# A change to a kernel

A Trainium2 kernel in raw Bass. Each change is traced through the code before it is run; then its result is given, and at the end why.

## The inputs

From the reference program:

~~~python
D_MODEL = 1024
BATCH = 1
SEQ = 1024
DEPTH = 2
HEAD_DIM = 64
A_HEADS = D_MODEL // 4 // HEAD_DIM
A_WIDTH = A_HEADS * HEAD_DIM
B_HEADS = D_MODEL // 2 // (2 * HEAD_DIM)
B_QK = B_HEADS * 2 * HEAD_DIM
B_V = B_HEADS * 2 * HEAD_DIM
C_WIDTH = D_MODEL // 4
MIX_WIDTH = A_WIDTH + B_V + C_WIDTH
IN_COLS = 3 * A_WIDTH + 2 * B_QK + B_V + 3 * C_WIDTH
SPLITS = (A_WIDTH, 2 * A_WIDTH, 3 * A_WIDTH,
          3 * A_WIDTH + B_QK, 3 * A_WIDTH + 2 * B_QK, 3 * A_WIDTH + 2 * B_QK + B_V,
          3 * A_WIDTH + 2 * B_QK + B_V + C_WIDTH, 3 * A_WIDTH + 2 * B_QK + B_V + 2 * C_WIDTH)
DILATED_PATTERNS = ((128, 1), (512, 4), (2048, 16))
Q_BLOCK = 128
CONV_WIDTH = 3
D_FF = ((8 * D_MODEL // 3 + 127) // 128) * 128
ROPE_THETA = 500000.0
ROPE_FRACTION = 4
NORM_EPS = 1e-6
SUBLN_EPS = 1e-5
kernel_name = "hybrid_dilated_diffattn_shortconv_block"
_drawn_inputs = setup_inputs
def setup_inputs(seed: int = 0) -> dict:
    key = jax.random.key(seed)
    ks = jax.random.split(key, 16)
    def nrm(k, shape, scale):
        return jax.random.normal(k, shape, jnp.float32) * scale
    return {
        "x": nrm(ks[0], (BATCH, SEQ, D_MODEL), 1.0),
        "positions": jnp.tile(jnp.arange(SEQ, dtype=jnp.int32)[None, :], (BATCH, 1)),
        "norm_mix_g": 1.0 + nrm(ks[1], (DEPTH, D_MODEL), 0.05),
        "w_in": nrm(ks[2], (DEPTH, D_MODEL, IN_COLS), D_MODEL ** -0.5),
        "lambda_q1": nrm(ks[3], (DEPTH, HEAD_DIM), 0.1),
        "lambda_k1": nrm(ks[4], (DEPTH, HEAD_DIM), 0.1),
        "lambda_q2": nrm(ks[5], (DEPTH, HEAD_DIM), 0.1),
        "lambda_k2": nrm(ks[6], (DEPTH, HEAD_DIM), 0.1),
        "subln_g": 1.0 + nrm(ks[7], (DEPTH, 2 * HEAD_DIM), 0.05),
        "conv_mix_w": nrm(ks[8], (DEPTH, CONV_WIDTH, C_WIDTH), CONV_WIDTH ** -0.5),
        "w_out": nrm(ks[9], (DEPTH, MIX_WIDTH, D_MODEL), MIX_WIDTH ** -0.5),
        "norm_ffn_g": 1.0 + nrm(ks[10], (DEPTH, D_MODEL), 0.05),
        "w_up": nrm(ks[11], (DEPTH, D_MODEL, 2 * D_FF), D_MODEL ** -0.5),
        "conv_ffn_w": nrm(ks[12], (DEPTH, CONV_WIDTH, D_FF), CONV_WIDTH ** -0.5),
        "w_down": nrm(ks[13], (DEPTH, D_FF, D_MODEL), D_FF ** -0.5),
        "final_g": 1.0 + nrm(ks[14], (D_MODEL,), 0.05),
    }
def setup_inputs(seed=0):
    import zlib
    import numpy as np
    out = dict(_drawn_inputs(seed))
    spreads = {}
    factors = {}
    for name, (base, spread) in spreads.items():
        noise = np.random.default_rng([zlib.crc32(name.encode()), seed]).standard_normal(out[name].shape)
        drawn = base * np.exp(spread * noise) if base else spread * noise
        out[name] = __import__('jax').numpy.asarray(drawn.astype(out[name].dtype))
    for name, factor in factors.items():
        out[name] = (out[name] * factor).astype(out[name].dtype)
    return out
~~~

## The kernel

This version passes the check below. Parts that the changes do not touch are left out, as marked.

~~~python
import math
from contextlib import ExitStack
import numpy as np
import concourse.bass as bass
import concourse.mybir as mybir
P = 128
D_MODEL = 1024
SEQ = 1024
DEPTH = 2
HEAD_DIM = 64
A_UNITS = D_MODEL // 4 // P
B_UNITS = D_MODEL // 2 // P
# ... lines 13 to 15 left out
KT = D_MODEL // P
QB = SEQ // P
HALF = 512
TAPS = 3
# ... lines 20 to 25 stand in the diff
MIX_UNITS = A_UNITS + B_UNITS + C_UNITS
# ... lines 27 to 32 stand in the diff
V_CONV_MIX = 2 * KT
V_CONV_FFN = V_CONV_MIX + TAPS * C_UNITS
V_SUBLN = V_CONV_FFN + TAPS * F_TILES
# ... lines 36 to 38 left out
V_NEG_LAM = V_ONE_LESS + 1
V_SUBLN_SCALED = V_NEG_LAM + 1
NV = V_SUBLN_SCALED + 1
TWO_PI = 2 * math.pi
# ... lines 43 to 45 left out
ROUNDER = 1.5 * 2 ** 23
SIN_END = 3.1415925
class Seen:
# ... lines 49 to 52 left out
        return self.count[semaphore]
    def settle(self, engine):
        for semaphore, n in self.count.items():
# ... lines 56 to 62 stand in the diff
    with ctx:
        def sbuf(name, shape, dtype=f32):
            return ctx.enter_context(nc.sbuf_tensor(name, shape, dtype))
        def sem(name):
            return ctx.enter_context(nc.semaphore(name))
        h = sbuf("h", [P, KT, SEQ])
        x_hi = sbuf("x_hi", [P, KT, SEQ], f32r)
        x_lo = sbuf("x_lo", [P, KT, SEQ], f32r)
        stage = sbuf("stage", [P, W_SLOTS, D_MODEL])
        w_hi = sbuf("w_hi", [P, W_SLOTS, D_MODEL], f32r)
        w_lo = sbuf("w_lo", [P, W_SLOTS, D_MODEL], f32r)
        mix_hi = sbuf("mix_hi", [P, SEQ], f32r)
        mix_lo = sbuf("mix_lo", [P, SEQ], f32r)
        q_cur, k_cur = sbuf("q_cur", [P, SEQ]), sbuf("k_cur", [P, SEQ])
        v_cur = sbuf("v_cur", [P, QB, P])
        q_next, k_next = sbuf("q_next", [P, SEQ]), sbuf("k_next", [P, SEQ])
        v_next = sbuf("v_next", [P, SEQ])
        shuffled = sbuf("shuffled", [P, SEQ])
        prob = sbuf("prob", [P, 2, 2, SEQ])
        prob_t = sbuf("prob_t", [P, 2, HALF])
        heads = sbuf("heads", [P, QB, P])
        square = sbuf("square", [P, P])
        rstd_all = sbuf("rstd_all", [P, SEQ])
        padded = sbuf("padded", [P, TAPS - 1 + SEQ])
        cos_t, sin_t = sbuf("cos_t", [P, SEQ]), sbuf("sin_t", [P, SEQ])
        eye, ones = sbuf("eye", [P, P]), sbuf("ones", [P, P])
# ... lines 89 to 96 stand in the diff
        neg_top = sbuf("neg_top", [P, 2, 2])
        total, share = sbuf("total", [P, 2, 2]), sbuf("share", [P, 2, 2])
# ... lines 99 to 125 stand in the diff
        spread_done = sem("spread_done")
        rstd_ready = sem("rstd_ready")
        cur_ready = sem("cur_ready")
        next_ready, next_free = sem("next_ready"), sem("next_free")
        v_ready, v_turned = sem("v_ready"), sem("v_turned")
        v_kept = sem("v_kept")
        score_done, score_free = sem("score_done"), sem("score_free")
        top_ready, exp_done = sem("top_ready"), sem("exp_done")
        prob_ready, prob_free = sem("prob_ready"), sem("prob_free")
        turned_done, turned_out = sem("turned_done"), sem("turned_out")
        head_done, head_free = sem("head_done"), sem("head_free")
        head_sums_ready = sem("head_sums_ready")
        heads_ready = sem("heads_ready")
        heads_turned = sem("heads_turned")
# ... lines 140 to 146 stand in the diff
        block = ctx.enter_context(nc.Block())
# ... lines 148 to 157 stand in the diff
                    sp.wait_ge(stage_free, seen(stage_free))
                    sp.dma_start(stage[:, s, :], rounds[bass.ds(r, 1), s, :, :].rearrange("o p n -> (o p) n"))\
                      .then_inc(stage_full[s], 16)
                seen.settle(sp)
            for m in range(KT):
                sp.wait_ge(out_ready, m + 1)
                sp.dma_start(out_t[m * P:(m + 1) * P, :], h[:, m, :]).then_inc(out_done, 16)
            sp.wait_ge(out_done, 16 * KT)
        @block.gpsimd
        def _(pool):
            seen = Seen()
            pool.sem_inc(stage_free, W_SLOTS)
            with pool.Fori(0, TILES // W_SLOTS):
                for s in range(W_SLOTS):
                    pool.wait_ge(stage_full[s], seen(stage_full[s], 16))
                    pool.wait_ge(w_free, seen(w_free))
                    pool.tensor_copy(w_hi[:, s, :], stage[:, s, :]).then_inc(pool_seq, 1)
# ... lines 175 to 178 left out
                    pool.sem_inc(w_ready, 1)
                    pool.sem_inc(stage_free, 1)
                seen.settle(pool)
        @block.tensor
        def _(pe):
            seen = Seen()
            slot = [0]
            def next_slot():
                s = slot[0]
                slot[0] = (s + 1) % W_SLOTS
                return s
            def three_pass(out, slices, moving, start, stop):
                (s, w), (hi, lo) = slices, moving
# ... lines 192 to 214 stand in the diff
                pe.wait_ge(w_ready, seen(w_ready))
                pe.wait_ge(mix_ready, seen(mix_ready))
                for m in range(KT):
                    pe.wait_ge(down_free, seen(down_free))
                    for n in range(2):
                        t = slice(n * HALF, (n + 1) * HALF)
                        begun, ended = three_pass(bank(DOWN + 2 * (m % pairs) + n), (s, slice(m * P, (m + 1) * P)),
                                                  (mix_hi[:, t], mix_lo[:, t]), True, True)
# ... lines 223 to 248 stand in the diff
                pe.wait_ge(score_free, seen(score_free))
                keys = (i + 1) * P
                rows = slice(HEAD_DIM * j, HEAD_DIM * (j + 1))
                for n in range(0, keys, HALF):
                    wide = min(HALF, keys - n)
                    last = pe.matmul(ps[:, SCORE + 2 * j + n // HALF, 0:wide], q_cur[rows, i * P:(i + 1) * P],
                                     k_cur[rows, n:n + wide], start=True, stop=True)
                last.then_inc(score_done, 1)
            def turn(source, blocks):
                for b in range(blocks):
                    last = pe.transpose(ps[:, TURNED, b * P:(b + 1) * P], source[:, b * P:(b + 1) * P], eye[:, :])
                last.then_inc(turned_done, 1)
# ... lines 261 to 266 left out
            def end_attend(i, dilated):
                todo = groups(i, dilated)
                pe.wait_ge(head_free, seen(head_free))
                for n, (j, b0, blocks) in enumerate(todo):
# ... lines 271 to 276 left out
                    for b in range(b0, b0 + blocks):
                        dims = slice(HEAD_DIM * j, HEAD_DIM * (j + 1)) if dilated else slice(0, P)
                        last = pe.matmul(ps[:, HEAD, dims], prob_t[:, n % 2, (b - b0) * P:(b - b0 + 1) * P],
                                         v_cur[:, b, dims], start=b == 0, stop=b == i)
                last.then_inc(head_done, 1)
            def turn_v():
                pe.wait_ge(v_ready, seen(v_ready))
                for b in range(QB):
                    last = pe.transpose(ps[:, TURNED + b // 4, (b % 4) * P:(b % 4 + 1) * P],
                                        v_next[:, b * P:(b + 1) * P], eye[:, :])
                last.then_inc(v_turned, 1)
            def turn_heads():
                pe.wait_ge(heads_ready, seen(heads_ready))
                for b in range(QB):
                    last = pe.transpose(ps[:, SCORE + b // 4, (b % 4) * P:(b % 4 + 1) * P], heads[:, b, :], eye[:, :])
                last.then_inc(heads_turned, 1)
            def unit(dilated):
                for i in range(QB):
# ... lines 295 to 305 left out
                    if i:
                        end_attend(i - 1, dilated)
                start_attend(QB - 1, dilated)
                end_attend(QB - 1, dilated)
                s = next_slot()
                project_half(s, 0)
# ... lines 312 to 325 stand in the diff
                    unit(True)
                    seen.settle(pe)
                with pe.Fori(0, B_UNITS - 1):
# ... lines 329 to 331 left out
                for _ in range(3):
                    project()
                down()
                down(last=True)
# ... lines 336 to 342 stand in the diff
                    for _ in range(2):
                        project()
                        project()
                        down()
# ... lines 347 to 366 stand in the diff
            def keep_turned(out):
                act.wait_ge(turned_done, seen(turned_done))
                act.activation(out, ps[:, TURNED, 0:out.shape[-1]], ACT.Copy).then_inc(turned_out, 1)
            def keep_v():
                act.wait_ge(v_turned, seen(v_turned))
                act.activation(v_cur[:, :, :].rearrange("p b d -> p (b d)"), bank(TURNED, 2), ACT.Copy)\
                   .then_inc(v_kept, 1)
            def keep_next():
                for new, cur in ((q_next, q_cur), (k_next, k_cur)):
                    act.wait_ge(next_ready, seen(next_ready))
                    act.activation(cur[:, :], new[:, :], ACT.Copy).then_inc(act_seq, 1)
                    act.wait_ge(act_seq, seen(act_seq))
                act.sem_inc(cur_ready, 1)
                act.sem_inc(next_free, 1)
            def keep_head(i, dilated):
                act.wait_ge(head_done, seen(head_done))
                if dilated:
                    for j in range(2):
                        dims = slice(HEAD_DIM * j, HEAD_DIM * (j + 1))
                        act.activation(heads[:, i, dims], ps[:, HEAD, dims], ACT.Copy, scale=share[:, i % 2, j:j + 1])\
                           .then_inc(act_seq, 1)
                        act.wait_ge(act_seq, seen(act_seq))
                else:
                    act.activation(heads[:, i, :], ps[:, HEAD, 0:P], ACT.Copy).then_inc(act_seq, 1)
                    act.wait_ge(act_seq, seen(act_seq))
                    act.activation(square[:, :], ps[:, HEAD, 0:P], ACT.Square, accum_out=head_sums[:, i:i + 1])\
                       .then_inc(act_seq, 1)
                    act.wait_ge(act_seq, seen(act_seq))
                act.sem_inc(head_free, 1)
# ... lines 396 to 401 left out
            def keep_hi(source):
                act.wait_ge(value_ready, seen(value_ready))
                act.activation(mix_hi[:, :], source, ACT.Copy).then_inc(hi_ready, 1)
            def unit(dilated, next_attends=True):
# ... lines 406 to 408 left out
                for i in range(QB):
                    sizes = [min(4, i + 1 - b) for _ in range(2 if dilated else 1) for b in range(0, i + 1, 4)]
                    for n in range(max(2, len(sizes))):
                        if n < len(sizes):
                            keep_turned(prob_t[:, n % 2, 0:sizes[n] * P])
                        if n < 2 and i + 1 < QB:
                            exps(i + 1, 1 - n, dilated)
                    act.wait_ge(turned_done, seen.count[turned_done]).then_inc(prob_free, 1)
                    keep_head(i, dilated)
                act.sem_inc(heads_ready if dilated else head_sums_ready, 1)
# ... lines 419 to 426 stand in the diff
            def hidden(f):
                conv_center(k_next[:, :], taps[:, TAPS * (f % 2) + 2:TAPS * (f % 2) + 3])
                act.wait_ge(conv_ready, seen(conv_ready))
# ... lines 430 to 443 stand in the diff
            with act.Fori(0, DEPTH):
                keep_rstd()
                keep_next()
# ... lines 447 to 451 left out
                    unit(False)
                    seen.settle(act)
                unit(False, next_attends=False)
# ... lines 455 to 462 stand in the diff
                seen.settle(act)
                with act.Fori(0, (F_TILES - 2) // 2):
# ... lines 465 to 489 stand in the diff
                   .then_inc(dve_seq, 1)
# ... lines 491 to 502 stand in the diff
                dve.wait_ge(dve_seq, seen(dve_seq))
                dve.tensor_scalar(y.bitcast(i32), mean.bitcast(i32), 1, None, ALU.arith_shift_right)\
                   .then_inc(dve_seq, 1)
                dve.wait_ge(dve_seq, seen(dve_seq))
                dve.tensor_scalar(y.bitcast(i32), y.bitcast(i32), -1.0, float(0x5F3759DF), ALU.mult, ALU.add)\
                   .then_inc(dve_seq, 1)
                dve.wait_ge(dve_seq, seen(dve_seq))
                for _ in range(3):
                    dve.scalar_tensor_tensor(t, y, -0.5, y, ALU.mult, ALU.mult).then_inc(dve_seq, 1)
                    dve.wait_ge(dve_seq, seen(dve_seq))
                    dve.tensor_tensor(t, t, mean, ALU.mult).then_inc(dve_seq, 1)
                    dve.wait_ge(dve_seq, seen(dve_seq))
                    dve.scalar_tensor_tensor(y, t, 1.5, y, ALU.add, ALU.mult).then_inc(dve_seq, 1)
                    dve.wait_ge(dve_seq, seen(dve_seq))
                return y
            def start_norm():
# ... lines 519 to 524 left out
                dve.sem_inc(diag_ready, 1)
                dve.wait_ge(rstd_ready, seen(rstd_ready))
            def rotate(x):
                swap = [p ^ (ROPE_DIMS // 2) for p in range(32)]
                dve.stream_shuffle(shuffled[:, :], x[:, :], swap).then_inc(dve_seq, 1)
                dve.wait_ge(dve_seq, seen(dve_seq))
                dve.tensor_tensor(shuffled[:, :], shuffled[:, :], sin_t[:, :], ALU.mult).then_inc(dve_seq, 1)
                dve.wait_ge(dve_seq, seen(dve_seq))
                dve.tensor_tensor(x[:, :], x[:, :], cos_t[:, :], ALU.mult).then_inc(dve_seq, 1)
                dve.wait_ge(dve_seq, seen(dve_seq))
                dve.tensor_tensor(x[:, :], x[:, :], shuffled[:, :], ALU.add).then_inc(dve_seq, 1)
                dve.wait_ge(dve_seq, seen(dve_seq))
                dve.sem_inc(next_ready, 1)
            def tops(i, dilated):
# ... lines 539 to 541 left out
                for j in (1, 0):
# ... lines 543 to 548 left out
                    dve.sem_inc(top_ready, 1)
                    if i < QB - 1:
                        dve.sem_inc(score_free, 1)
            def weigh(i):
                keys, at = (i + 1) * P, i % 2
                for j in (1, 0):
# ... lines 555 to 563 left out
                    dve.sem_inc(prob_ready, 1)
            def subtract(i):
# ... lines 566 to 575 left out
                dve.scalar_tensor_tensor(p0, p0, share[:, at, 0:1], p1, ALU.mult, ALU.add).then_inc(dve_seq, 1)
                dve.wait_ge(dve_seq, seen(dve_seq))
                dve.sem_inc(prob_ready, 1)
            def keep_lo(source, gain=1.0):
                dve.wait_ge(hi_ready, seen(hi_ready))
                dve.scalar_tensor_tensor(mix_lo[:, :], source, gain, mix_hi[:, :].bitcast(f32),
                                         ALU.mult, ALU.subtract).then_inc(dve_seq, 1)
                dve.wait_ge(dve_seq, seen(dve_seq))
                dve.sem_inc(mix_ready, 1)
            def unit(dilated, next_attends=True):
# ... lines 586 to 598 left out
                if not dilated:
# ... lines 600 to 605 left out
                    dve.sem_inc(heads_ready, 1)
# ... lines 607 to 614 left out
                if next_attends:
                    dve.sem_inc(v_ready, 1)
                    dve.sem_inc(score_free, 2)
            def conv_taps(out, tap):
                dve.wait_ge(gate_used, seen(gate_used))
                for back in (1, 2):
# ... lines 621 to 634 stand in the diff
                dve.wait_ge(silu_done, seen(silu_done))
                dve.tensor_tensor(k_next[:, :], k_next[:, :], q_next[:, :], ALU.mult).then_inc(dve_seq, 1)
                dve.wait_ge(dve_seq, seen(dve_seq))
                dve.sem_inc(value_ready, 1)
                keep_lo(k_next[:, :])
            dve.memset(ones[:, :], 1.0).then_inc(dve_seq, 1)
            dve.wait_ge(dve_seq, seen(dve_seq))
            dve.memset(padded[:, 0:TAPS - 1], 0.0).then_inc(dve_seq, 1)
            dve.wait_ge(dve_seq, seen(dve_seq))
# ... lines 644 to 690 stand in the diff
                dve.tensor_tensor(vec[:, layer, c], lam_exp[:, 2 * layer + 1:2 * layer + 2],
                                  lam_exp[:, 2 * layer:2 * layer + 1], ALU.subtract).then_inc(dve_seq, 1)
                dve.wait_ge(dve_seq, seen(dve_seq))
                dve.tensor_tensor(vec[:, layer, c], vec[:, layer, c],
                                  vec[:, layer, V_LAM_INIT:V_LAM_INIT + 1], ALU.subtract).then_inc(dve_seq, 1)
                dve.wait_ge(dve_seq, seen(dve_seq))
                dve.tensor_tensor(vec[:, layer, V_SUBLN_SCALED:V_SUBLN_SCALED + 1],
                                  vec[:, layer, V_SUBLN:V_SUBLN + 1],
                                  vec[:, layer, V_ONE_LESS:V_ONE_LESS + 1], ALU.mult).then_inc(dve_seq, 1)
# ... lines 700 to 713 stand in the diff
                seen.settle(dve)
                with dve.Fori(0, A_UNITS):
# ... lines 716 to 723 left out
                def gate(c, x):
                    dve.tensor_tensor(padded[:, TAPS - 1:], c[:, :], x[:, :], ALU.mult).then_inc(dve_seq, 1)
                    dve.wait_ge(dve_seq, seen(dve_seq))
                    dve.sem_inc(gate_ready, 1)
                def convolve(u, b, c):
                    conv_taps(c, lambda j: lay[:, V_CONV_MIX + TAPS * u + j:V_CONV_MIX + TAPS * u + j + 1])
                    dve.tensor_tensor(heads_flat, b[:, :], c[:, :], ALU.mult).then_inc(dve_seq, 1)
# ... lines 731 to 734 left out
                dve.sem_inc(value_ready, 1)
                evacuate(1, second[0])
                keep_lo(heads_flat)
                for out in second[1:]:
                    for n in range(2):
                        evacuate(n, out)
                gate(second[1], second[2])
                convolve(1, second[0], second[1])
                for m in range(KT):
                    add_down(m)
# ... lines 745 to 756 stand in the diff
                    load_taps(pair * (2 * TAPS) + V_CONV_FFN, 2)
                    hidden(0)
                    hidden(1)
                    seen.settle(dve)
                add_last_down(V_NEXT_G)
# ... lines 762 to 768 stand in the diff
def by_feature(a):
    return np.reshape(a, (-1, P)).T
def weight_stream(w_in, w_out, w_up, w_down):
    def projection(w, c):
        return w[:, c:c + P].reshape(KT, P, P).transpose(1, 0, 2).reshape(P, KT * P)
# ... lines 774 to 780 left out
    for layer in range(DEPTH):
# ... lines 782 to 796 left out
def kernel(x, positions, norm_mix_g, w_in, lambda_q1, lambda_k1, lambda_q2, lambda_k2, subln_g, conv_mix_w,
# ... lines 798 to 803 left out
        np.asarray(a) for a in (x, positions, norm_mix_g, w_in, lambda_q1, lambda_k1, lambda_q2, lambda_k2,
                                subln_g, conv_mix_w, w_out, norm_ffn_g, w_up, conv_ffn_w, w_down, final_g))
    vectors = np.zeros((P, DEPTH, NV), np.float32)
    for layer in range(DEPTH):
        v = vectors[:, layer]
        v[:, V_FFN_G:V_FFN_G + KT] = by_feature(norm_ffn_g[layer])
        v[:, V_NEXT_G:V_NEXT_G + KT] = by_feature(norm_mix_g[layer + 1] if layer + 1 < DEPTH else final_g)
        for j in range(TAPS):
            v[:, V_CONV_MIX + j:V_CONV_FFN:TAPS] = by_feature(conv_mix_w[layer, j])
            v[:, V_CONV_FFN + j:V_SUBLN:TAPS] = by_feature(conv_ffn_w[layer, j])
        v[:, V_SUBLN] = subln_g[layer]
        for n, a in enumerate((lambda_q1, lambda_k1, lambda_q2, lambda_k2)):
# ... lines 816 to 834 stand in the diff
    nc = bacc.Bacc("TRN2", target_bir_lowering=False, num_devices=1)
    ins = [nc.dram_tensor(n, a.shape, mybir.dt.from_np(a.dtype), kind="ExternalInput").ap() for n, a in arrays.items()]
    out = nc.dram_tensor("out_t", (D_MODEL, SEQ), mybir.dt.float32, kind="ExternalOutput").ap()
    build(nc, *ins, out)
    result = run_bass_kernel_spmd(nc, [arrays], core_ids=[0])
    return np.ascontiguousarray(result.results[0]["out_t"].T)[None]
~~~

## The check

Each version is built for the chip and then run in the instruction-level simulator with its race detector on. The run must end, and the outputs must be finite and agree with the reference within bounds. A version can fail by a data race, a semaphore race, a deadlock, NaN or inf, wrong values, a read of memory that it has not written, or a refusal by the build. The simulator fills memory that was never written with NaN and refuses most reads of bytes that still belong to an earlier tile. The race detector takes semaphore waits and drains, with what follows from them, as order. Queue order serves between TensorE's matmuls and transposes, except in the row-tile case below; on another engine it does not order a compute instruction's write after an earlier compute instruction's read, whatever the distance. It also counts as data races, when nothing orders them, two engines on one PSUM bank and 32-partition quadrant, reads included; two matmuls from different row tiles of one tiling mode into one bank and quadrant; and two Pool instructions in which different Q7 cores both read or both write the same 16 partitions, the cores being counted from each operand's start partition. A wait on an engine's compute instruction covers its earlier compute instructions. Most reads of SBUF or PSUM bytes last written under another tensor's name are refused, padding included.

## Change 1, to the kernel above

~~~diff
--- before.py
+++ after.py
@@ -20,6 +20,9 @@
 DILATED = ((128, 1), (512, 4), (2048, 16))
 ROPE_DIMS = HEAD_DIM // 4
 ROPE_THETA = 500000.0
+ROPE_PAIRS = ROPE_DIMS // 2
+CHUNKS = P // ROPE_PAIRS
+CHUNK = SEQ // CHUNKS
 NORM_EPS, SUBLN_EPS = 1e-6, 1e-5
 SCALE = HEAD_DIM ** -0.5
 NEG = -1e30
@@ -27,6 +30,7 @@
 LAYER_TILES = 4 * MIX_UNITS + 3 * F_TILES
 TILES = DEPTH * LAYER_TILES
 W_SLOTS = 2
+SQUARES_BEHIND = 3
 DOWN_PAIRS = 3
 FILLED = 4
 V_FFN_G, V_NEXT_G = 0, KT
@@ -56,7 +60,7 @@
             if n:
                 engine.wait_ge(semaphore, n).then_inc(semaphore, -n)
                 self.count[semaphore] = 0
-def build(nc, x_t, positions, stream, vectors, first_g, columns, identity, masks, out_t):
+def build(nc, x_t, positions, stream, vectors, first_g, frequency, identity, masks, out_t):
     f32, f32r, bf16, i32 = (mybir.dt.float32, mybir.dt.float32r, mybir.dt.bfloat16, mybir.dt.int32)
     ALU, ACT = mybir.AluOpType, mybir.ActivationFunctionType
     ctx = ExitStack()
@@ -89,8 +93,8 @@
         mask = sbuf("mask", [P, 3, SEQ], bf16)
         vec = sbuf("vec", [P, DEPTH, NV])
         lay = sbuf("lay", [P, NV])
-        g0 = sbuf("g0", [P, KT])
-        col = sbuf("col", [P, 2])
+        gain = sbuf("gain", [P, KT])
+        freq = sbuf("freq", [P, 1])
         taps = sbuf("taps", [P, 2 * TAPS])
         lam = sbuf("lam", [P, 2 * DEPTH])
         lam_exp = sbuf("lam_exp", [P, 2 * DEPTH])
@@ -99,27 +103,32 @@
         head_sums = sbuf("head_sums", [P, QB])
         rs = sbuf("rs", [P, 4, QB])
         ps = ctx.enter_context(nc.psum_tensor("ps", [P, 8, HALF], f32))
-        turns, angle = q_next, k_next
-        squares = (q_cur, k_cur)
+        squares = (q_cur[:, :], k_cur[:, :], prob[:, 0, 1, :], prob[:, 1, 1, :])
         diagonal = prob[:, 0, 0, :]
         heads_flat = heads[:, :, :].rearrange("p b d -> p (b d)")
+        place, angle, turns, minus_sin, plus_sin, cosine = (
+            heads_flat[:, n * CHUNK:(n + 1) * CHUNK] for n in range(6))
         def bank(b, n=1):
             return ps[:, b:b + n, :].rearrange("p b t -> p (b t)")
         PROJ, SCORE, TURNED, HEAD = 0, 2, 6, 7
         DOWN = SCORE
+        SPARE = SCORE + 2
         stage_full = [sem(f"stage_full{s}") for s in range(W_SLOTS)]
         stage_free = sem("stage_free")
         w_ready, w_free = sem("w_ready"), sem("w_free")
         pool_seq = sem("pool_seq")
-        consts_in, pos_in = sem("consts_in"), sem("pos_in")
+        vectors_in, gain_in = sem("vectors_in"), sem("gain_in")
+        eye_in, masks_in = sem("eye_in"), sem("masks_in")
+        pos_in, tables_in = sem("pos_in"), sem("tables_in")
         x_in = [sem(f"x_in{m}") for m in range(KT)]
-        consts_pe = sem("consts_pe")
+        lam_ready = sem("lam_ready")
         dve_seq, act_seq = sem("dve_seq"), sem("act_seq")
-        x_ready = sem("x_ready")
+        x_lo_ready = sem("x_lo_ready")
         half_done, half_free = sem("half_done"), sem("half_free")
         down_done, down_free = sem("down_done"), sem("down_free")
         mix_ready = sem("mix_ready")
-        h_new, x_hi_ready = sem("h_new"), sem("x_hi_ready")
+        h_new = sem("h_new")
+        x_hi_ready, x_hi_kept = sem("x_hi_ready"), sem("x_hi_kept")
         squares_ready, squares_used = sem("squares_ready"), sem("squares_used")
         sum_done = sem("sum_done")
         diag_ready = sem("diag_ready")
@@ -140,7 +149,7 @@
         value_ready, hi_ready = sem("value_ready"), sem("hi_ready")
         gate_ready, gate_used = sem("gate_ready"), sem("gate_used")
         conv_ready, silu_done = sem("conv_ready"), sem("silu_done")
-        angle_ready, trig_done = sem("angle_ready"), sem("trig_done")
+        angle_ready, tables_free = sem("angle_ready"), sem("tables_free")
         lam_summed = sem("lam_summed")
         lam_exped = sem("lam_exped")
         out_ready, out_done = sem("out_ready"), sem("out_done")
@@ -148,10 +157,7 @@
         @block.sync
         def _(sp):
             seen = Seen()
-            for source, tile in ((vectors, vec[:, :, :].rearrange("p l v -> p (l v)")), (first_g, g0[:, :]),
-                                 (columns, col[:, :]), (identity, eye[:, :]),
-                                 (masks, mask[:, :, :].rearrange("p m t -> p (m t)"))):
-                sp.dma_start(tile, source).then_inc(consts_in, 16)
+            sp.dma_start(vec[:, :, :].rearrange("p l v -> p (l v)"), vectors).then_inc(vectors_in, 16)
             rounds = stream.rearrange("(r s) p n -> r s p n", s=W_SLOTS)
             with sp.Fori(0, TILES // W_SLOTS) as r:
                 for s in range(W_SLOTS):
@@ -192,23 +198,21 @@
                 first = pe.matmul(out, w_hi[:, s, w], hi, start=start, stop=False)
                 pe.matmul(out, w_hi[:, s, w], lo, start=False, stop=False)
                 return first, pe.matmul(out, w_lo[:, s, w], hi, start=False, stop=stop)
-            def project_half(s, n, first=False):
+            def project_half(s, n):
                 t = slice(n * HALF, (n + 1) * HALF)
                 if n == 0:
                     pe.wait_ge(w_ready, seen(w_ready))
                 pe.wait_ge(half_free, seen(half_free))
                 for k in range(KT):
-                    if first and n == 0:
-                        pe.wait_ge(x_ready, seen(x_ready))
                     begun, last = three_pass(bank(PROJ + n), (s, slice(k * P, (k + 1) * P)),
                                              (x_hi[:, k, t], x_lo[:, k, t]), k == 0, k == KT - 1)
                     if n == 0 and k == 0:
                         begun.then_inc(w_free, 1)
                 last.then_inc(half_done, 1)
-            def project(first=False):
+            def project():
                 s = next_slot()
                 for n in range(2):
-                    project_half(s, n, first)
+                    project_half(s, n)
             def down(last=False):
                 pairs = 2 if last else DOWN_PAIRS
                 s = next_slot()
@@ -223,26 +227,56 @@
                         if m == 0 and n == 0:
                             begun.then_inc(w_free, 1)
                     ended.then_inc(down_done, 1)
-                    if last and m:
-                        sum_squares(m - 1)
-                if last:
-                    sum_squares(KT - 1)
+                    if last and m >= SQUARES_BEHIND:
+                        sum_squares(m - SQUARES_BEHIND)
             def sum_squares(m):
                 pe.wait_ge(squares_ready, seen(squares_ready))
                 for b in range(QB):
-                    last = pe.matmul(ps[:, HEAD, b:b + 1], squares[m % 2][:, b * P:(b + 1) * P], ones[:, 0:1],
+                    last = pe.matmul(ps[:, HEAD, b:b + 1], squares[m % 4][:, b * P:(b + 1) * P], ones[:, 0:1],
                                      start=m == 0 and b == 0, stop=m == KT - 1, skip_group_check=True)
                 if m == KT - 1:
                     last.then_inc(sum_done, 1)
-                elif m < KT - 2:
+                elif m < KT - 4:
                     last.then_inc(squares_used, 1)
-            def start_normed():
-                project(first=True)
+            def spread():
                 pe.wait_ge(diag_ready, seen(diag_ready))
                 for n in range(2):
                     last = pe.matmul(bank(SCORE + n), ones[:, :], diagonal[:, n * HALF:(n + 1) * HALF],
                                      start=True, stop=True)
                 last.then_inc(spread_done, 1)
+            def start_normed():
+                slots = (next_slot(), next_slot())
+                banks = (PROJ, SPARE)
+                pe.wait_ge(half_free, seen(half_free, 2))
+                for s, first_bank in zip(slots, banks):
+                    pe.wait_ge(w_ready, seen(w_ready))
+                    for k in range(KT):
+                        w = slice(k * P, (k + 1) * P)
+                        if s == slots[0]:
+                            pe.wait_ge(x_hi_ready, seen(x_hi_ready))
+                        for n in range(2):
+                            t = slice(n * HALF, (n + 1) * HALF)
+                            begun = pe.matmul(bank(first_bank + n), w_hi[:, s, w], x_hi[:, k, t],
+                                              start=k == 0, stop=False)
+                            if s == slots[0] and k == 0 and n == 0:
+                                begun.then_inc(w_free, 1)
+                            pe.matmul(bank(first_bank + n), w_lo[:, s, w], x_hi[:, k, t], start=False, stop=False)
+                        if s == slots[0] and 1 <= k <= SQUARES_BEHIND:
+                            sum_squares(KT - SQUARES_BEHIND + k - 1)
+                for s, first_bank in zip(slots, banks):
+                    for k in range(KT):
+                        w = slice(k * P, (k + 1) * P)
+                        if s == slots[0]:
+                            pe.wait_ge(x_lo_ready, seen(x_lo_ready))
+                        for n in range(2):
+                            last = pe.matmul(bank(first_bank + n), w_hi[:, s, w], x_lo[:, k, n * HALF:(n + 1) * HALF],
+                                             start=False, stop=k == KT - 1)
+                            if k == KT - 1:
+                                last.then_inc(half_done, 1)
+                            elif s == slots[1] and k == 0 and n == 0:
+                                last.then_inc(w_free, 1)
+                    if s == slots[0]:
+                        spread()
             def scores(i, j):
                 if i == 0 and j == 1:
                     pe.wait_ge(cur_ready, seen(cur_ready))
@@ -312,14 +346,14 @@
                 turn_heads()
                 project_half(s, 1)
                 down()
-            pe.wait_ge(consts_pe, seen(consts_pe))
+            pe.wait_ge(lam_ready, seen(lam_ready))
             pe.matmul(ps[:, TURNED, 0:2 * DEPTH], ones[:, :], lam[:, :], start=True, stop=True).then_inc(lam_summed, 1)
-            for m in range(KT):
+            for m in range(KT - SQUARES_BEHIND):
                 sum_squares(m)
+            pe.wait_ge(eye_in, 16)
             seen.settle(pe)
             with pe.Fori(0, DEPTH):
                 start_normed()
-                project()
                 project()
                 seen.settle(pe)
                 with pe.Fori(0, A_UNITS):
@@ -336,7 +370,6 @@
                 start_normed()
                 project()
                 project()
-                project()
                 down()
                 seen.settle(pe)
                 with pe.Fori(0, (F_TILES - 2) // 2):
@@ -347,20 +380,32 @@
                     seen.settle(pe)
                 down(last=True)
                 seen.settle(pe)
-            pe.wait_ge(diag_ready, seen(diag_ready))
-            for n in range(2):
-                last = pe.matmul(bank(SCORE + n), ones[:, :], diagonal[:, n * HALF:(n + 1) * HALF],
-                                 start=True, stop=True)
-            last.then_inc(spread_done, 1)
+            for m in range(KT - SQUARES_BEHIND, KT):
+                sum_squares(m)
+            spread()
         @block.scalar
         def _(act):
             seen = Seen()
-            def prepare(m, g):
-                act.wait_ge(h_new, seen(h_new))
-                act.activation(x_hi[:, m, :], h[:, m, :], ACT.Copy, scale=g).then_inc(x_hi_ready, 1)
-                if m >= 2:
+            def square_tile(m, loaded):
+                if loaded:
+                    act.wait_ge(x_in[m], 16)
+                else:
+                    act.wait_ge(h_new, seen(h_new))
+                if m >= 4:
                     act.wait_ge(squares_used, seen(squares_used))
-                act.activation(squares[m % 2][:, :], h[:, m, :], ACT.Square).then_inc(squares_ready, 1)
+                act.activation(squares[m % 4], h[:, m, :], ACT.Square).then_inc(squares_ready, 1)
+            def head_tile(m):
+                act.activation(x_hi[:, m, :], h[:, m, :], ACT.Copy, scale=gain[:, m:m + 1]).then_inc(act_seq, 1)
+                act.wait_ge(act_seq, seen(act_seq))
+                act.sem_inc(x_hi_ready, 1)
+                act.sem_inc(x_hi_kept, 1)
+            def prepare(loaded=False):
+                for m in range(KT):
+                    square_tile(m, loaded)
+                    if SQUARES_BEHIND + 1 <= m < KT - 1:
+                        head_tile(m - SQUARES_BEHIND - 1)
+                for m in range(KT - SQUARES_BEHIND - 2, KT):
+                    head_tile(m)
             def keep_rstd():
                 act.wait_ge(spread_done, seen(spread_done))
                 act.activation(rstd_all[:, :], bank(SCORE, 2), ACT.Copy).then_inc(rstd_ready, 1)
@@ -419,8 +464,8 @@
                 if next_attends:
                     keep_next()
                 act.wait_ge(heads_turned, seen(heads_turned))
-                gain = 1.0 if dilated else lay[:, V_SUBLN_SCALED:V_SUBLN_SCALED + 1]
-                act.activation(mix_hi[:, :], bank(SCORE, 2), ACT.Copy, scale=gain).then_inc(hi_ready, 1)
+                head_gain = 1.0 if dilated else lay[:, V_SUBLN_SCALED:V_SUBLN_SCALED + 1]
+                act.activation(mix_hi[:, :], bank(SCORE, 2), ACT.Copy, scale=head_gain).then_inc(hi_ready, 1)
             def conv_center(out, tap):
                 act.wait_ge(gate_ready, seen(gate_ready))
                 act.activation(out, padded[:, TAPS - 1:], ACT.Copy, scale=tap).then_inc(gate_used, 1)
@@ -430,14 +475,24 @@
                 act.activation(k_next[:, :], k_next[:, :], ACT.Silu).then_inc(silu_done, 1)
                 keep_hi(k_next[:, :])
             act.sem_inc(head_free, 1)
-            act.dma_start(v_next[:, :].bitcast(i32), positions).then_inc(pos_in, 16)
+            act.dma_start(place.bitcast(i32), positions).then_inc(pos_in, 16)
+            act.dma_start(freq[:, :], frequency).then_inc(pos_in, 16)
+            act.dma_start(gain[:, :], first_g).then_inc(gain_in, 16)
             for m in range(KT):
                 act.dma_start(h[:, m, :], x_t[m * P:(m + 1) * P, :]).then_inc(x_in[m], 16)
-            for m in range(KT):
-                prepare(m, g0[:, m:m + 1])
-            for wave, out in ((angle, sin_t), (turns, cos_t)):
-                act.wait_ge(angle_ready, seen(angle_ready))
-                act.activation(out[:, :], wave[:, :], ACT.Sin).then_inc(trig_done, 1)
+            act.dma_start(eye[:, :], identity).then_inc(eye_in, 16)
+            act.dma_start(mask[:, :, :].rearrange("p m t -> p (m t)"), masks).then_inc(masks_in, 16)
+            act.wait_ge(angle_ready, seen(angle_ready))
+            for wave, out in ((turns, minus_sin), (angle, plus_sin), (place, cosine)):
+                act.activation(out, wave, ACT.Sin).then_inc(act_seq, 1)
+            act.wait_ge(act_seq, seen(act_seq, 3))
+            act.wait_ge(tables_free, 1)
+            for head in (0, HEAD_DIM):
+                for row, table, source in ((head, sin_t, minus_sin), (head + ROPE_PAIRS, sin_t, plus_sin),
+                                           (head, cos_t, cosine), (head + ROPE_PAIRS, cos_t, cosine)):
+                    act.dma_start(table[row:row + ROPE_PAIRS, :], source).then_inc(tables_in, 16)
+            act.wait_ge(gain_in, 16)
+            prepare(loaded=True)
             act.wait_ge(lam_summed, seen(lam_summed))
             act.activation(lam_exp[:, :], ps[:, TURNED, 0:2 * DEPTH], ACT.Exp).then_inc(lam_exped, 1)
             seen.settle(act)
@@ -455,8 +510,7 @@
                 for u, out in enumerate((k_next[:, :], k_cur[:, :])):
                     conv_center(out, lay[:, V_CONV_MIX + TAPS * u + 2:V_CONV_MIX + TAPS * u + 3])
                     keep_hi(heads_flat)
-                for m in range(KT):
-                    prepare(m, lay[:, V_FFN_G + m:V_FFN_G + m + 1])
+                prepare()
                 keep_rstd()
                 hidden(0)
                 hidden(1)
@@ -465,25 +519,26 @@
                     hidden(0)
                     hidden(1)
                     seen.settle(act)
-                for m in range(KT):
-                    prepare(m, lay[:, V_NEXT_G + m:V_NEXT_G + m + 1])
+                prepare()
                 seen.settle(act)
             keep_rstd()
         @block.vector
         def _(dve):
             seen = Seen()
-            def evacuate(n, out):
+            def evacuate(n, out, first_bank=PROJ):
                 t = slice(n * HALF, (n + 1) * HALF)
                 dve.wait_ge(half_done, seen(half_done))
-                dve.tensor_tensor(out[:, t], bank(PROJ + n), rstd_all[:, t], ALU.mult).then_inc(dve_seq, 1)
-                dve.wait_ge(dve_seq, seen(dve_seq))
-                dve.sem_inc(half_free, 1)
-            def absorb(m, g):
-                dve.wait_ge(x_hi_ready, seen(x_hi_ready))
-                dve.scalar_tensor_tensor(x_lo[:, m, :], h[:, m, :], g, x_hi[:, m, :].bitcast(f32),
-                                         ALU.mult, ALU.subtract).then_inc(dve_seq, 1)
-                dve.wait_ge(dve_seq, seen(dve_seq))
-                dve.sem_inc(x_ready, 1)
+                dve.tensor_tensor(out[:, t], bank(first_bank + n), rstd_all[:, t], ALU.mult).then_inc(dve_seq, 1)
+                dve.wait_ge(dve_seq, seen(dve_seq))
+                if first_bank == PROJ:
+                    dve.sem_inc(half_free, 1)
+            def absorb():
+                for m in range(KT):
+                    dve.wait_ge(x_hi_kept, seen(x_hi_kept))
+                    dve.scalar_tensor_tensor(x_lo[:, m, :], h[:, m, :], gain[:, m:m + 1], x_hi[:, m, :].bitcast(f32),
+                                             ALU.mult, ALU.subtract).then_inc(dve_seq, 1)
+                    dve.wait_ge(dve_seq, seen(dve_seq))
+                    dve.sem_inc(x_lo_ready, 1)
             def add_down(m, pairs=DOWN_PAIRS):
                 dve.wait_ge(down_done, seen(down_done))
                 dve.tensor_tensor(h[:, m, :], bank(DOWN + 2 * (m % pairs), 2), h[:, m, :], ALU.add)\
@@ -491,12 +546,11 @@
                 dve.wait_ge(dve_seq, seen(dve_seq))
                 dve.sem_inc(down_free, 1)
             def add_last_down(g):
+                dve.tensor_copy(gain[:, :], lay[:, g:g + KT]).then_inc(dve_seq, 1)
+                dve.wait_ge(dve_seq, seen(dve_seq))
                 for m in range(KT):
                     add_down(m, 2)
                     dve.sem_inc(h_new, 1)
-                    if m:
-                        absorb(m - 1, lay[:, g + m - 1:g + m])
-                absorb(KT - 1, lay[:, g + KT - 1:g + KT])
             def rsqrt(sums, width, eps):
                 mean, y, t = rs[:, 0, :], rs[:, 1, :], rs[:, 2, :]
                 dve.tensor_scalar(mean, sums, 1.0 / width, eps, ALU.mult, ALU.add).then_inc(dve_seq, 1)
@@ -621,14 +675,14 @@
                     dve.scalar_tensor_tensor(out[:, :], padded[:, TAPS - 1 - back:TAPS - 1 - back + SEQ],
                                              tap(TAPS - 1 - back), out[:, :], ALU.mult, ALU.add).then_inc(dve_seq, 1)
                     dve.wait_ge(dve_seq, seen(dve_seq))
-            def hidden(f, down=True):
+            def hidden(f, down=True, up_bank=PROJ):
                 for n in range(2):
                     evacuate(n, padded[:, TAPS - 1:])
                 dve.sem_inc(gate_ready, 1)
                 conv_taps(k_next, lambda j: taps[:, TAPS * (f % 2) + j:TAPS * (f % 2) + j + 1])
                 dve.sem_inc(conv_ready, 1)
                 for n in range(2):
-                    evacuate(n, q_next)
+                    evacuate(n, q_next, up_bank)
                 if down:
                     for m in range(KT):
                         add_down(m)
@@ -644,47 +698,42 @@
             dve.sem_inc(half_free, 2)
             dve.sem_inc(down_free, DOWN_PAIRS)
             dve.sem_inc(w_free, 1)
-            dve.wait_ge(consts_in, seen(consts_in, 16 * 5))
+            dve.wait_ge(vectors_in, 16)
             for layer in range(DEPTH):
                 for n in range(2):
                     c = V_LAMBDA + 2 * n
                     dve.tensor_tensor(lam[:, 2 * layer + n:2 * layer + n + 1], vec[:, layer, c:c + 1],
                                       vec[:, layer, c + 1:c + 2], ALU.mult).then_inc(dve_seq, 1)
                     dve.wait_ge(dve_seq, seen(dve_seq))
-            dve.sem_inc(consts_pe, 1)
-            dve.wait_ge(pos_in, seen(pos_in, 16))
-            dve.tensor_copy(angle[:, :], v_next[:, :].bitcast(i32)).then_inc(dve_seq, 1)
-            dve.wait_ge(dve_seq, seen(dve_seq))
-            dve.tensor_scalar(angle[:, :], angle[:, :], col[:, 0:1], None, ALU.mult).then_inc(dve_seq, 1)
-            dve.wait_ge(dve_seq, seen(dve_seq))
-            dve.tensor_scalar(turns[:, :], angle[:, :], 1 / TWO_PI, None, ALU.mult).then_inc(dve_seq, 1)
-            dve.wait_ge(dve_seq, seen(dve_seq))
-            dve.tensor_scalar(turns[:, :], turns[:, :], ROUNDER, None, ALU.add).then_inc(dve_seq, 1)
-            dve.wait_ge(dve_seq, seen(dve_seq))
-            dve.tensor_scalar(turns[:, :], turns[:, :], -ROUNDER, None, ALU.add).then_inc(dve_seq, 1)
+            dve.sem_inc(lam_ready, 1)
+            dve.wait_ge(pos_in, 32)
+            dve.tensor_copy(angle, place.bitcast(i32)).then_inc(dve_seq, 1)
+            dve.wait_ge(dve_seq, seen(dve_seq))
+            dve.tensor_scalar(angle, angle, freq[:, 0:1], None, ALU.mult).then_inc(dve_seq, 1)
+            dve.wait_ge(dve_seq, seen(dve_seq))
+            dve.tensor_scalar(turns, angle, 1 / TWO_PI, None, ALU.mult).then_inc(dve_seq, 1)
+            dve.wait_ge(dve_seq, seen(dve_seq))
+            dve.tensor_scalar(turns, turns, ROUNDER, None, ALU.add).then_inc(dve_seq, 1)
+            dve.wait_ge(dve_seq, seen(dve_seq))
+            dve.tensor_scalar(turns, turns, -ROUNDER, None, ALU.add).then_inc(dve_seq, 1)
             dve.wait_ge(dve_seq, seen(dve_seq))
             for part in (TURN_A, TURN_B, TURN_C):
-                dve.scalar_tensor_tensor(angle[:, :], turns[:, :], -part, angle[:, :], ALU.mult, ALU.add).then_inc(dve_seq, 1)
-                dve.wait_ge(dve_seq, seen(dve_seq))
-            dve.tensor_scalar(angle[:, :], angle[:, :], -SIN_END, SIN_END, ALU.max, ALU.min).then_inc(dve_seq, 1)
+                dve.scalar_tensor_tensor(angle, turns, -part, angle, ALU.mult, ALU.add).then_inc(dve_seq, 1)
+                dve.wait_ge(dve_seq, seen(dve_seq))
+            dve.tensor_scalar(angle, angle, -SIN_END, SIN_END, ALU.max, ALU.min).then_inc(dve_seq, 1)
+            dve.wait_ge(dve_seq, seen(dve_seq))
+            dve.tensor_scalar(turns, angle, -1.0, None, ALU.mult).then_inc(dve_seq, 1)
+            dve.wait_ge(dve_seq, seen(dve_seq))
+            dve.tensor_tensor(place, turns, angle, ALU.min).then_inc(dve_seq, 1)
+            dve.wait_ge(dve_seq, seen(dve_seq))
+            dve.tensor_scalar(place, place, math.pi / 2, None, ALU.add).then_inc(dve_seq, 1)
             dve.wait_ge(dve_seq, seen(dve_seq))
             dve.sem_inc(angle_ready, 1)
-            dve.tensor_scalar(turns[:, :], angle[:, :], -1.0, None, ALU.mult).then_inc(dve_seq, 1)
-            dve.wait_ge(dve_seq, seen(dve_seq))
-            dve.tensor_tensor(turns[:, :], turns[:, :], angle[:, :], ALU.min).then_inc(dve_seq, 1)
-            dve.wait_ge(dve_seq, seen(dve_seq))
-            dve.tensor_scalar(turns[:, :], turns[:, :], math.pi / 2, None, ALU.add).then_inc(dve_seq, 1)
-            dve.wait_ge(dve_seq, seen(dve_seq))
-            dve.sem_inc(angle_ready, 1)
-            for m in range(KT):
-                dve.wait_ge(x_in[m], seen(x_in[m], 16))
-                dve.sem_inc(h_new, 1)
-                if m:
-                    absorb(m - 1, g0[:, m - 1:m])
-            absorb(KT - 1, g0[:, KT - 1:KT])
-            dve.wait_ge(trig_done, seen(trig_done, 2))
-            dve.tensor_scalar(sin_t[:, :], sin_t[:, :], col[:, 1:2], None, ALU.mult).then_inc(dve_seq, 1)
-            dve.wait_ge(dve_seq, seen(dve_seq))
+            dve.memset(sin_t[:, :], 0.0).then_inc(dve_seq, 1)
+            dve.wait_ge(dve_seq, seen(dve_seq))
+            dve.memset(cos_t[:, :], 1.0).then_inc(dve_seq, 1)
+            dve.wait_ge(dve_seq, seen(dve_seq))
+            dve.sem_inc(tables_free, 1)
             dve.wait_ge(lam_exped, seen(lam_exped))
             for layer in range(DEPTH):
                 c = slice(V_NEG_LAM, V_NEG_LAM + 1)
@@ -700,14 +749,20 @@
                 dve.wait_ge(dve_seq, seen(dve_seq))
             seen.settle(dve)
             with dve.Fori(0, DEPTH) as layer:
-                dve.tensor_copy(lay[:, :], vec[:, bass.ds(layer, 1), :].rearrange("p o v -> p (o v)")).then_inc(dve_seq, 1)
-                dve.wait_ge(dve_seq, seen(dve_seq))
+                absorb()
+                dve.tensor_copy(lay[:, :], vec[:, bass.ds(layer, 1), :].rearrange("p o v -> p (o v)"))\
+                   .then_inc(dve_seq, 1)
+                dve.wait_ge(dve_seq, seen(dve_seq))
+                dve.wait_ge(eye_in, 16)
                 start_norm()
+                for out, first_bank in ((q_next, PROJ), (k_next, SPARE)):
+                    for n in range(2):
+                        evacuate(n, out, first_bank)
                 dve.sem_inc(score_free, 2)
-                for out in (q_next, k_next):
-                    for n in range(2):
-                        evacuate(n, out)
-                    rotate(out)
+                dve.wait_ge(tables_in, 16 * 8)
+                rotate(q_next)
+                rotate(k_next)
+                dve.wait_ge(masks_in, 16)
                 for n in range(2):
                     evacuate(n, v_next)
                 dve.sem_inc(v_ready, 1)
@@ -745,12 +800,13 @@
                 dve.sem_inc(value_ready, 1)
                 keep_lo(heads_flat)
                 add_last_down(V_FFN_G)
+                absorb()
                 start_norm()
                 def load_taps(at, n):
                     dve.tensor_copy(taps[:, 0:TAPS * n], lay[:, bass.ds(at, TAPS * n)]).then_inc(dve_seq, 1)
                     dve.wait_ge(dve_seq, seen(dve_seq))
                 load_taps(V_CONV_FFN, 2)
-                hidden(0, down=False)
+                hidden(0, down=False, up_bank=SPARE)
                 hidden(1)
                 seen.settle(dve)
                 with dve.Fori(1, F_TILES // 2) as pair:
@@ -762,7 +818,7 @@
                 seen.settle(dve)
             start_norm()
             for m in range(KT):
-                dve.scalar_tensor_tensor(h[:, m, :], h[:, m, :], lay[:, V_NEXT_G + m:V_NEXT_G + m + 1],
+                dve.scalar_tensor_tensor(h[:, m, :], h[:, m, :], gain[:, m:m + 1],
                                          rstd_all[:, :], ALU.mult, ALU.mult).then_inc(dve_seq, 1)
                 dve.wait_ge(dve_seq, seen(dve_seq))
                 dve.sem_inc(out_ready, 1)
@@ -816,19 +872,15 @@
             v[:HEAD_DIM, V_LAMBDA + n] = a[layer]
         lam_init = 0.8 - 0.6 * math.exp(-0.3 * layer)
         v[:, V_LAM_INIT], v[:, V_ONE_LESS] = lam_init, 1.0 - lam_init
-    columns = np.zeros((P, 2), np.float32)
-    half = ROPE_DIMS // 2
-    freq = (np.float32(ROPE_THETA) ** (-(np.arange(half, dtype=np.float32) * np.float32(2.0) / ROPE_DIMS)))
-    for start in (0, HEAD_DIM):
-        columns[start:start + half] = np.stack([freq, -np.ones(half)], axis=1)
-        columns[start + half:start + ROPE_DIMS] = np.stack([freq, np.ones(half)], axis=1)
+    freq = (np.float32(ROPE_THETA) ** (-(np.arange(ROPE_PAIRS, dtype=np.float32) * np.float32(2.0) / ROPE_DIMS)))
+    chunks = np.reshape(positions, (1, CHUNKS, CHUNK))
     arrays = {
         "x_t": np.ascontiguousarray(x[0].T),
-        "positions": np.ascontiguousarray(np.broadcast_to(positions, (P, SEQ))),
+        "positions": np.broadcast_to(chunks, (ROPE_PAIRS, CHUNKS, CHUNK)).reshape(P, CHUNK).copy(),
         "stream": weight_stream(w_in, w_out, w_up, w_down),
         "vectors": vectors.reshape(P, DEPTH * NV),
         "first_g": np.ascontiguousarray(by_feature(norm_mix_g[0])),
-        "columns": columns,
+        "frequency": np.repeat(freq, CHUNKS)[:, None].astype(np.float32),
         "identity": np.eye(P, dtype=np.float32),
         "masks": dilated_masks().reshape(P, 3 * SEQ).astype(ml_dtypes.bfloat16),
     }
~~~

### Trace

1. The diff, hunk by hunk.
- Constants: ROPE_PAIRS = 8, CHUNKS = 16, CHUNK = 64; SQUARES_BEHIND = 3.
- Tiles: `g0` becomes `gain` [P, 8], `col` becomes `freq` [P, 1]; `squares` has four entries: q_cur, k_cur, prob[:,0,1,:], prob[:,1,1,:]; `diagonal` stays prob[:,0,0,:]. Six 64-column pieces of `heads` hold the rope work. SPARE is banks 4 and 5.
- Semaphores: one each for the vectors, gain, eye and masks loads, x_lo_ready, x_hi_kept, tables_in, tables_free, lam_ready.
- PE: sum_squares lags by three; start_normed runs two projections, PROJ (0,1) and SPARE (4,5), high passes first, low passes later.
- ACT: square_tile, head_tile, prepare; new DMAs; sine tables by DMA.
- DVE: evacuate with a bank, absorb in one loop, add_last_down copies gain, rope on [P, 64].
- Host: chunked positions, repeated frequencies.

2. Rope layout. Host positions are [8,16,64] reshaped to [128,64]: partition p = 16*pair + chunk. Frequency repeats 16 per pair, so it matches. The DMA `table[row:row + ROPE_PAIRS, :]` is [8,1024] and `source` is [128,64]: both hold 8192 elements, in row-major order pair, chunk, column. Source partition 16*pair + chunk goes to row+pair, columns chunk*64 onward. Are unequal shapes accepted by `dma_start`? The Trainium skill does not say; element counts agree, and both sides lead with the partition dim. Some doubt remains only about the builder.

3. Sign and values. sin_t rows 0..7 get minus_sin = Sin(turns) with turns = -angle; rows 8..15 get plus_sin. The former column was -1 for the first half and +1 for the second, which matches. cosine = Sin(place), place = min(-angle, angle) + pi/2 = pi/2 - |angle|. Other rows: sin 0, cos 1; formerly frequency 0 gave sin 0 and cos 1. Match.
Order: memsets of the whole tables, then `tables_free` 1, then ACT waits `tables_free` and issues the DMAs. `act.wait_ge(act_seq, seen(act_seq, 3))` covers the three sines. ACT writes minus_sin, plus_sin, cosine at pieces 3, 4, 5, while place, angle, turns are 0, 1, 2: no overlap. `place` is loaded as i32 bits and DVE copies it as int under the same tensor. Closed by `pos_in` 32, for two DMAs of 16 on one semaphore, with the full sum waited.

4. Do other waits cover the rope buffers' reuse? `heads` is next written by ACT in keep_head (and by DVE in convolve); the table DMAs read `heads` pieces. DVE waits `tables_in, 16 * 8` in start of layer 0 before rotate; keep_head needs next_ready after rotate, so it is ordered. On layer 1, tables_in still holds 128: `wait_ge` passes, and settle does not count it since `seen` was not used. The same for eye_in, masks_in: plain literals, never decremented, monotone.

5. Could the ACT queue block? ACT: DMAs, wait angle_ready (DVE: pos_in, vectors_in), tables_free (DVE), then prepare. DVE then waits lam_exped, which ACT gives after prepare and lam_summed. PE: lam_ready, lam matmul, then sum_squares(0..4). ACT prepare: square m=0..3 free; m=4 waits squares_used 1 after PE sum_squares(0). sum_squares signals for m < 4: m = 0..3, four signals; ACT waits for m = 4..7, four. PE before the loop does 0..4 and gives four. Tile 5, 6, 7 squares go to slots 1, 2, 3, consumed by PE in start_normed. ACT reaches lam_exped without needing x_lo. Good; absorb comes in the DVE loop after that.

6. Head order in prepare: inside, `4 <= m < 7`: m=4 head 0, m=5 head 1, m=6 head 2. Then range(8-3-2=3, 8): 3..7. Eight in order. x_hi_ready 8 increments, PE eight waits; x_hi_kept eight, DVE eight.

7. ACT `act.wait_ge(act_seq, seen(act_seq))` in head_tile precedes sem_inc: the data has landed. square_tile increments squares_ready on completion. lam_exp: PSUM TURNED bank read by ACT, PE wrote it before; fine. Head bank 7: sum_squares writes there, and lam in bank 6.

8. PE settle. `seen.settle(pe)` waits for each semaphore with its count and subtracts. At entry PE has seen squares_ready 5; settle waits >=5 and subtracts 5 while ACT may have incremented up to 8. Is a clear unordered with an increment a semaphore race? Remaining increments 6..8 come from ACT unordered with the decrement. Previously, the setup's squares all preceded the settle: sum_squares(0..7). Now squares_ready's last three increments may land before or after the subtraction. A subtraction commutes, and later waits on 1, 2, 3 count the residue. But the wait `>=5` satisfied while value may be 8 is no problem in value. The same already happens in the passing code: w_free, with mixed producers; `seen.settle(pe)` subtracts w_ready while Pool keeps adding, `half_free` was incremented 2 ahead. stage_free is settled by SP while Pool increments it. So unordered decrement against increments by another engine is accepted by the detector in the passing version.

9. The PE loop's end-state: at the DEPTH tail, `down(last=True)` issues sums 0..4, then settle; three remaining go to the next start_normed or, after the loop, to `for m in range(5, 8): sum_squares(m)`, `spread()`. Counts per iteration: in the loop the body's start_normed consumes 3, mid down(last) 5, start_normed 3, last down 5: consistent with ACT's 8+8 per iteration. x_hi_ready after the loop: ACT's last prepare emits eight that PE never waits; also x_hi_kept unread. No deadlock.
squares_used: PE gives 4, ACT takes 4 per prepare. Good.

10. Squares overwrite hazards. prepare tile 0..3 writes q_cur, k_cur and prob halves without waiting. Did PE finish reading last use? Slots 0..3 of tiles 4..7 were read by PE sum_squares(4..7) with no used signal; later ACT prepares come after keep_rstd (spread_done, PE later in order). PE completes in program order, so that covers. prob[:, 0/1, 1, :] used by attention: last prob read by PE before heads; ACT waits heads_turned etc. DVE's weigh and subtract, which write prob last, signal prob_ready to PE, then comes turned_done to ACT. `conv_center(..k_cur)` is ACT's write of k_cur in the convolve stage, u=1 output: DVE conv_taps reads and writes second[1]; then ACT squares into k_cur for m=1 after h_new, which DVE signals after convolve. `second` includes left-out names; evacuated tiles precede h_new on DVE.
diagonal prob[:,0,0,:] is written by start_norm on DVE after sum_done; disjoint from squares prob[:,*,1,:].

11. Bank collisions in start_normed: PROJ wait `half_free, seen(half_free, 2)`: both halves. SPARE banks 4, 5: who used them? SCORE layout: `SCORE + 2*j` for j=1 uses banks 4, 5; down uses 2..7 with three pairs, and last uses 2 pairs: 2..5. So down(last)'s m odd output lies in banks 4, 5, read by DVE add_down(m=7). PE start_normed writes bank 4 once x_hi_ready; the SPARE high pass starts after the first group's k=7, which waited for x_hi_ready 8. That comes after ACT head 7, after square 7, after h_new 8, after add_down(7). Ordered, by x_hi_ready. In the setup: no earlier use. In the mid-layer, m=7's add_down is covered identically.
sum_squares in bank 7 during the high passes: DVE reads sum_done afterwards. In down(last), HEAD bank 7 is outside pairs 2..5. But the earlier down() with three pairs uses banks 6, 7 for m%3==2: last m=5; down(last) first waits down_free per m. The first sums, at m=3 of last, come after down_free waits. With DOWN_PAIRS = 3 credits, last's m=0 wait needs previous m=5 freed, m=1 m=6, m=2 m=7. m=3 needs own m=0. So bank 7 is free by m=0. And banks: last m=0 uses 2,3; previous m=6 uses 2,3, previous m=7 uses 4,5. Is last m=0 waiting for previous m=6? down_free totals: 3 + adds. The wait for last m=0 is the 9th+... after one down (8 waits), last m=0 needs cumulative 9 = 3+6 adds, i.e. m=0..5 freed; m=6 in banks 2,3 is not yet freed. That is existing code, before the change, in the passing kernel; the `project()` calls stand between but for the pair `down(); down(last=True)` none does.

12. Correcting step 11's worry: the credit line is in the unchanged code and DVE order settles part: PE before the last down waits `mix_ready`, which DVE increments in keep_lo, after convolve(1,...), after `for m in range(KT): add_down(m)`. So all eight adds precede. Closed by mix_ready. In the FFN the last down is likewise preceded by hidden's adds.

13. spread: after the PROJ low passes, writes banks 2, 3. Banks 2,3 last read by add_down(6), ordered. Does the sequence deadlock? PE low pass waits x_lo_ready from absorb, which waits x_hi_kept; then DVE start_norm waits sum_done, already issued after sum 7 (k=3), then diag_ready; PE spread waits diag_ready; ACT keep_rstd; DVE evacuates. PE second group low pass continues without rstd, half_done. Fine. sum_squares(5..7) at k=1,2,3 wait squares_ready 6..8, signalled by ACT before heads 3..7: squares 7 precedes head 3 and is fine.

14. half_done order: slot 0 gives half_done at k=7 for n=0 and n=1; then slot 1 likewise. DVE evacuate four in that order: PROJ 0,1, SPARE 0,1. Increment on k=7 n=0 means that bank is done; n=1 writes another bank. half_free only for PROJ; taken 2, given 2. The next project waits half_free twice: fine. SPARE then is reused by scores: score_free 2 is now after all four evacuations, and so scores j=1 (banks 4, 5) cannot run before. In FFN: hidden(0, down=False) reads SPARE via evacuate; the next PE after start_normed is project(), project(), down(): down's m=1 writes banks 4,5 after mix_ready of hidden(0)'s keep_lo, later than evacuate. Closed. The ACT read of banks 2,3 by keep_rstd precedes scores by rstd_ready and down by the same chain.

15. Weights. w_free: slot 0's first matmul gives w_free; slot 1's second w_free comes late, in its low pass at k=0. The scheme: DVE seeds w_free 1; a begun matmul of tile t releases the slot of tile t-1 (PE executes in order). Here slot 0's first matmul signals that the previous tile (in slot 1) is finished: right, and the next tile is slot 1's own. The signal at slot 1's k=0 low pass says slot 0 is done: slot 0's low passes are complete by then. PE needs w_ready 2 before: Pool needs w_free for tile 0, 1: seed plus previous. Good. slots cyclic over layers: tiles in layer are 4*8+3*F even handling is unchanged; the order of the stream unchanged: project twice = start_normed.
`elif` at slot 1 k=0, n=0: `last` is that matmul. Good.

16. PSUM accumulation: two groups in banks 0,1 and 4,5 with bank 7 sums between, each in its own bank; `start=k==0` in each. has_written per bank is safe. sum_squares start only for m==0, b==0; the group in HEAD spans the high passes with no other start there: spread is banks 2,3. In the setup, lam in bank 6. Between down(last) and start_normed, no bank 7 write. Good.

17. x_hi overwrite: head_tile of new layer writes x_hi while PE may read older projections? The last projections precede mix_ready/downs, ordered via h_new. x_lo in absorb likewise. `gain` copy in add_last_down: gain's earlier readers are ACT head_tile and DVE absorb. ACT's earlier reads are ordered before through x_hi_kept. ACT's later reads: h_new follows. Layer: `lay` reload at loop top follows absorb: on layer 1, absorb uses gain, not lay. ACT readers of old lay (conv_center, head_gain) are long past. On layer 0, ACT `gain_in, 16`, DVE absorb reads gain: ordered through x_hi_kept.

18. DVE reads h in absorb during setup: x_in DMA is waited by ACT, relayed by x_hi_kept after act_seq. DVE add_down writes h while ACT still reads h? The ACT reads head_tile precede x_hi_kept 8; squares earlier. Fine. The final scale: `h` written by DVE after start_norm; ACT head_tile of the last prepare reads h and `gain`. Is the final in-place write ordered after ACT's head reads? After the loop DVE no longer calls absorb, so x_hi_kept is not waited. But start_norm waits `rstd_ready`, from ACT's keep_rstd, which follows prepare and settle in ACT's program. The waiting covers earlier instructions of ACT. Closed by rstd_ready.

19. ACT settle with x_hi, DVE settle. DVE settles in the loop: x_hi_kept count 16 per iteration (absorb twice): first absorb at loop top, second mid. ACT's prepare emits 8 in setup; consumed by layer 0 top. ACT's settle covers h_new, squares_used, act_seq. dve's unseen. After final, x_hi_kept leaves 8. Fine. PE's x_hi_ready same. Does act_seq stay consistent: three sines increments, `seen(act_seq, 3)`; head increments one each. Single engine. DVE dve_seq fine.

20. DMA semaphores: tables_in eight DMAs on one, full sum waited. x_in plain 16. masks_in on DVE relays to mask use in tops/weigh; eye relays to PE directly. eye is also read by start_norm's left-out lines after `dve.wait_ge(eye_in, 16)`. `freq` under its name. Semaphore waiting by both PE and DVE on eye_in is monotone. HWDGE on ACT queue is legal. The table DMAs write sin_t rows after memset, disjoint rows. DVE rotate waits 128. All of cos_t is written.
The prob read under other tensor names: same `prob`. heads first-read: sums and stream only after written.

21. Weighing. No definite fault was found. The riskiest access is the SPARE projection in banks 4 and 5, closed by `pe.wait_ge(x_hi_ready, seen(x_hi_ready))` at its eighth count and, for the scores, by `dve.sem_inc(score_free, 2)` after the four evacuations. Residual doubt rests on the reshaping table DMA and on the settle of squares_ready with three increments still due. Forecast: it passes.

Verdict before the run: it passes the check (chance of passing: 73 in 100).

### Result

The version failed with a data race.

~~~text
PsumBankConflict: PSUM bank conflict (core 0): DVE READ(ps) and the earlier PE WRITE(ps) both use PSUM bank 2, partitions 0-31, and nothing orders them: the earlier instruction is PE instruction #2386 and engine DVE is only synchronized with PE instructions through #2377.
Prior Instruction I-1852 :  PE Matmult out=[dt.float32@ps_set+1024:[[4096, 128], [1, 512]]] in=[dt.float32r@mix_hi_set:[[1024, 128], [1, 512]], dt.float32r@w_lo_set+1280:[[2048, 128], [1, 128]]] start_tensor_calc=False stop_tensor_calc=True tile_size=(128, 128) tile_position=(0, 0) 
Current Instruction I-4524 : DVE TensorTensor wait:S[down_done]>=17 out=[dt.float32@h_set:[[8192, 128], [1, 1024]]] in=[dt.float32@ps_set+1024:[[4096, 128], [1, 1024]], dt.float32@h_set:[[8192, 128], [1, 1024]]] op=AluOpType.add  update:S[dve_seq]++1
~~~

## Trying a fix

DVE's TensorTensor (down_done>=17, 16 earlier tiles plus one) is add_down(0) of a last down, reading banks 2 and 3. The prior Matmult reads w_lo at 1280 = 1024 + 256, so m=2, and writes bank 2, so pairs is 2. PE #2377 ends m=0; #2386 is nine matmuls on: six for m=1, three for m=2. DVE seeds `DOWN_PAIRS`, three credits, so m=2 needs only the 16 earlier adds. Formerly `sum_squares(0)` after m=1 waited for a square made after add_down(0); `if last and m >= SQUARES_BEHIND:` removed that order. A repair must make m wait for add m-2. Raising the awaited count by the missing pair does so without consuming a credit; reseeding would narrow every down. The line serves both last downs.

~~~diff
--- before.py
+++ after.py
@@ -220,5 +220,5 @@
                 pe.wait_ge(mix_ready, seen(mix_ready))
                 for m in range(KT):
-                    pe.wait_ge(down_free, seen(down_free))
+                    pe.wait_ge(down_free, seen(down_free) + DOWN_PAIRS - pairs)
                     for n in range(2):
                         t = slice(n * HALF, (n + 1) * HALF)
~~~

In a last down, m=2 now needs one add of that down, m=3 two, m=7 six. These adds depend only on tiles already issued, so no deadlock arises. Ordinary downs add zero, and the recorded count, hence the settling subtraction, stays unchanged. Bank 7's sums still follow the earlier adds. The main risk is a second fault hidden behind this early race, in the split projection, the squares' reuse or the table DMAs; none was found on recounting. Chance of passing: 84 in 100.

The patched version passed the check.

The pass confirms that the raised count orders PE behind the DVE reads in both last downs, and shows no second fault; the patched version was not run on a chip. It cures the fault. It gives up only the overlap of each tile with the unfinished read of its own banks, and keeps the three-tile lag of the sums. By the same count, seeding two credits at `dve.sem_inc(down_free, DOWN_PAIRS)` would also order the last downs, but it would make ordinary downs wait one add sooner than their three pairs need; that was not run.

## Why change 1 failed

The rule comes from the check and from the Trainium skill's PSUM page: PE writing and VectorE reading one bank and quadrant at the same time raises `PSUM_COLLISION`, and the reader mostly gets wrong data. What protected these lines was a wait meant for the squares, not `down_free`. On a chip the early write can also destroy an unread result; not run there.

The trace in hindsight. Step 11 is where it failed. It set two pairs beside three credits, then wrote "m=3 needs own m=0", which is true of the wait but was not compared with the banks: the first reuse comes one tile sooner. Step 11 tested only the border with the previous down, and step 12 closed it with `mix_ready`, which orders earlier adds alone and in fact guarantees that all three credits are there.

The removed lines `if last and m:` / `sum_squares(m - 1)` were never asked what order their wait carried; steps 5, 8 and 9 counted `squares_ready` and `squares_used` but not that side effect. Step 8 also concludes too widely that a decrement unordered with another engine's increments is accepted: an increment that a wait did not count is safe when it is ordered after the wait or after the increments that the wait counted. ACT's sixth to eighth `squares_ready` are ordered after the five counted ones, so that settle is safe. Step 21's "No definite fault" and its doubts about the table DMA and the settle pointed elsewhere; the message raises neither, and the patched version passed with both untouched.

To carry over. When a change delays or removes a wait inside a buffer-cycling loop, recount the credits against the number of buffers that loop really cycles, at the first reuse, because the moved wait may have been the only thing hiding an excess credit.
